# A change to a kernel

A Trainium2 kernel in raw Bass. Each change is traced through the code before it is run; then its result is given, and at the end why.

## The inputs

From the reference program:

~~~python
D_MODEL = 1024
BATCH = 1
SEQ = 256
DEPTH = 2
GRID_W = 64
CTX_LEN = 256
RMS_EPS = 1e-6
ROPE_BASE = 10000.0
FNET_GROUPS = 4
FNET_GROUP_DIM = 64
FNET_WIDTH = FNET_GROUPS * FNET_GROUP_DIM
NA_HEADS = 12
NA_HEAD_DIM = 64
NA_WIDTH = NA_HEADS * NA_HEAD_DIM
NA_KH = 8
NA_KW = 16
NA_KEYW = 2 * NA_KW
NA_NCB = GRID_W // NA_KW
AB_IN = FNET_WIDTH + 3 * NA_WIDTH
AB_OUT = FNET_WIDTH + NA_WIDTH
RET_HEADS = 4
RET_DK = D_MODEL // RET_HEADS
RET_DV = 2 * RET_DK
RET_QK = RET_HEADS * RET_DK
RET_V = RET_HEADS * RET_DV
RET_IN = 2 * RET_QK + 2 * RET_V
RET_CHUNK = 128
N_EXPERTS = 16
N_GROUPS = 4
EXPERTS_PER_GROUP = N_EXPERTS // N_GROUPS
TOP_K = 2
D_EXPERT = D_MODEL // 2
DEPTH_2 = 1
EPS = 1e-6
ATTN_GROUPS = ((128, 1), (512, 4), (2048, 16))
N_GROUPS_2 = 3
HEADS_PER_GROUP = 8
HEAD_DIM = 64
ATTN_WIDTH = HEADS_PER_GROUP * HEAD_DIM
N_ATTN_HEADS = N_GROUPS_2 * HEADS_PER_GROUP
ATTN_QKV_COLS = N_GROUPS_2 * 3 * ATTN_WIDTH
NUM_BUCKETS = 32
REL_MAX_DISTANCE = 1024
def setup_inputs(seed=0):
    out = dict(first_inputs(seed))
    for name, value in second_inputs(seed + 1).items():
        if name != "x":
            out[name + "_2"] = value
    return out
def setup_inputs(seed=0):
    import zlib
    import numpy as np
    out = dict(_drawn_inputs(seed))
    spreads = {}
    factors = {'na_rpb': 8.0,
     'norm_w_2': 3.946,
     'q_norm_w_2': 8.0,
     'k_norm_w_2': 8.0,
     'rel_bias_2': 3.478,
     'lb_fwd_2': 3.077,
     'lb_bwd_2': 3.207,
     'hg_norm_w_2': 8.0}
    for name, (base, spread) in spreads.items():
        noise = np.random.default_rng([zlib.crc32(name.encode()), seed]).standard_normal(out[name].shape)
        drawn = base * np.exp(spread * noise) if base else spread * noise
        out[name] = jnp.asarray(drawn.astype(out[name].dtype))
    for name, factor in factors.items():
        out[name] = (out[name] * factor).astype(out[name].dtype)
    return out
~~~

## The kernel

This version passes the check below. Parts that the changes do not touch are left out, as marked.

~~~python
from contextlib import ExitStack
import numpy as np
import concourse.bass as bass
from concourse import mybir
F32 = mybir.dt.float32
ALU = mybir.AluOpType
ACT = mybir.ActivationFunctionType
AX = mybir.AxisListType
P = 128
D = 1024
KT = D // P
SEQ = 256
T = 2 * SEQ
CTX, LAT = slice(0, SEQ), slice(SEQ, T)
SLOTS = 3
BLK = 4096
BIG = 1e30
EPS = 1e-6
GRID_W = 64
ROWS = SEQ // GRID_W
NA_H = 12
NA_KH, NA_KW = 8, 16
RPB_W = 2 * NA_KW - 1
RPB_HEAD = (2 * NA_KH - 1) * RPB_W
HD = 64
RET_H = 4
EXPERTS = 16
AT_H = 8
AT_G = 3
GROUPS = ((128, 1), (512, 4), (2048, 16))
BUCKETS = 32
HG = 8
CH = 32
NCH = SEQ // CH
B_ADA = 0
B_MIX = B_ADA + 24
B_MIXO = B_MIX + 5
B_MOE0 = B_MIXO + 2
B_RET = B_MOE0 + 48
B_RETO = B_RET + 12
B_MOE1 = B_RETO + 4
B_Z1 = B_MOE1 + 48
B_IB = B_Z1 + 12
B_Z2 = B_IB + 2
B_V2 = B_Z2 + 7
B_PA = B_V2 + 3
B_PB = B_PA + 1
B_WO = B_PB + 2
N_BLK = B_WO + 2
def columns(*parts):
    at, out = 0, {}
    for name, n in parts:
        out[name] = slice(at, at + n)
        at += n
    return out, at
CST, CST_N = columns(("ident", P), ("ones", P), ("ones64", P), ("flip", P), ("flip64", P), ("tie", 16))
CA, CA_N = columns(("dft64", 2 * P), ("cos", 2 * SEQ), ("msin", 2 * SEQ), ("keep8", GRID_W), ("shut8", GRID_W))
CB, CB_N = columns(("rcos", SEQ), ("rsin", SEQ), ("ctx_f", 2 * SEQ), ("ctx_b", 2 * SEQ), ("lat_f", 2 * SEQ),
                   ("lat_b", 2 * SEQ), ("twice", 2 * SEQ))
CC, CC_N = columns(("runs", SEQ), ("mask_f", P), ("mask_b", P), ("onehot", 511), ("shut8", 511))
SM, SM_N = columns(("c2", 2 * KT), ("ada_b", 96), ("norm_g", 4 * KT), ("final_g", KT), ("norm_w2", KT),
# ... lines 62 to 69 left out
def constants():
    f = np.float32
    i128 = np.arange(P)
    cst = np.zeros((P, CST_N), f)
# ... lines 74 to 76 left out
    cst[:, CST["ones64"]] = same64
    cst[:, CST["flip"]] = np.eye(P)[::-1]
    cst[:, CST["flip64"]] = same64 * (i128[:, None] % HD + i128[None] % HD == HD - 1)
    cst[:, CST["tie"]] = (np.arange(4)[None, :] < np.arange(4)[:, None]).reshape(1, 16)
    ca = np.zeros((P, CA_N), f)
    w64 = 2 * np.pi * np.outer(np.arange(64), np.arange(64)) / 64
    same = (i128[:, None] // 64 == i128[None] // 64)
    ca[:, CA["dft64"]] = np.concatenate([np.tile(np.cos(w64), (2, 2)) * same, np.tile(np.sin(w64), (2, 2)) * same], 1)
# ... lines 85 to 116 left out
    sel = np.zeros((EXPERTS, EXPERTS, P), f)
    sel[np.arange(EXPERTS), np.arange(EXPERTS)] = 1
    return dict(cst=cst, ca=ca, cb=cb, cc=cc, sel=sel.reshape(EXPERTS, EXPERTS * P))
def build(nc, w_all, h0, smalls, rpb, cst_d, ca_d, cb_d, cc_d, sel_d, toep_d, out_d, dbg=None):
    ctx = ExitStack()
    with ctx:
        def sb(name, cols):
            return ctx.enter_context(nc.sbuf_tensor(name, [P, cols], F32))
        def sem(name):
            return ctx.enter_context(nc.semaphore(name))
        ps = ctx.enter_context(nc.psum_tensor("ps", [P, 8, 512], F32))
        ring = sb("ring", SLOTS * BLK)
        hT = sb("hT", KT * T)[:, :].rearrange("p (k t) -> p k t", k=KT)
        XT = sb("XT", KT * T)[:, :].rearrange("p (k t) -> p k t", k=KT)
        cst = sb("cst", CST_N)
        sm = sb("sm", SM_N)
        c2s = sb("c2s", 2 * KT)
        modc = sb("modc", 2 * 96)[:, :].rearrange("p (l m s) -> p l m s", l=2, s=2)
# ... lines 135 to 138 left out
        tick = ctx.enter_context(nc.sbuf_tensor("tick", [P, 32], mybir.dt.bfloat16))
        arena = sb("arena", 30400)
        def area(at, cols):
            assert at + cols <= 30400
            return arena[:, at:at + cols]
        ident = cst[:, CST["ident"]]
        ones = cst[:, CST["ones"]]
        ones64 = cst[:, CST["ones64"]]
        flip, flip64 = cst[:, CST["flip"]], cst[:, CST["flip64"]]
# ... lines 148 to 158 left out
        silu_b = area(12288, 1024).rearrange("p (b t) -> p b t", b=2)
        gated = area(13312, 1024).rearrange("p (b t) -> p b t", b=2)
        hid = area(14336, 2048).rearrange("p (m t) -> p m t", m=4)
        sel = area(16384, 2048).rearrange("p (e m) -> p e m", e=EXPERTS)
        rt = area(18432, 1024)
        gateT = area(19456, 512)
        qR = area(0, 2048).rearrange("p (h ab t) -> p h ab t", h=4, ab=2)
        kR = area(2048, 4096).rearrange("p (h ab t) -> p h ab t", h=4, ab=2)
        vR = area(6144, 8192).rearrange("p (t c) -> p t c", t=4)
        gR = area(14336, 4096).rearrange("p (m t) -> p m t", m=16)
# ... lines 169 to 197 left out
        probsT2 = area(0, 768).rearrange("p (k q) -> p k q", k=6)
        ir2 = area(768, 1024).rearrange("p (b t) -> p b t", b=2)
        stat2 = area(1792, 64)
        ld_cst, ld_sm, ld_h, ld_rpb, ld_ca, ld_cb, ld_cc, ld_sel = map(sem, (
            "ld_cst", "ld_sm", "ld_h", "ld_rpb", "ld_ca", "ld_cb", "ld_cc", "ld_sel"))
        ld_bias2 = [sem(f"ld_bias2{j}") for j in range(2)]
        w_full = [sem(f"w_full{j}") for j in range(SLOTS)]
# ... lines 205 to 207 left out
        res_done = sem("res_done")
        dve_step, act_step = sem("dve_step"), sem("act_step")
# ... lines 210 to 215 left out
        rt_mm, rt_sig, gate_ready, gT_mm, gT_ev, gb_mm, gb_ev = map(sem, (
            "rt_mm", "rt_sig", "gate_ready", "gT_mm", "gT_ev", "gb_mm", "gb_ev"))
        up1, up3, silu_rdy, gated_rdy, hid_rdy, dn_mm, dn_free = map(sem, (
            "up1", "up3", "silu_rdy", "gated_rdy", "hid_rdy", "dn_mm", "dn_free"))
        rp_mm, rp_ev, rope_done, lg_ready, dk_arg, dk_exp, dk_rdy, rs_mm, rs_rdy, ro_mm, ro_ev, rn_mm, rn_std, rn_rdy = \
            map(sem, ("rp_mm", "rp_ev", "rope_done", "lg_ready", "dk_arg", "dk_exp", "dk_rdy", "rs_mm", "rs_rdy",
                      "ro_mm", "ro_ev", "rn_mm", "rn_std", "rn_rdy"))
        y_mm, y_ev = sem("y_mm"), sem("y_ev")
# ... lines 224 to 234 left out
        def slot(n, pattern=None, **kw):
            s = ring[:, (n % SLOTS) * BLK:(n % SLOTS + 1) * BLK]
            return s.rearrange(pattern, **kw) if pattern else s
        NORM_COLS = [(0, T), (0, T), (0, T), (SEQ, T), (SEQ, T), (SEQ, T)]
        NA_UNITS = [(seg, h, q) for seg in (1, 0) for h in range(NA_H) for q in range(2)]
        AT_UNITS = [(h, q) for h in range(AT_H) for q in range(2)]
        def na_q(seg, q):
            return slice(seg * SEQ + q * P, seg * SEQ + (q + 1) * P)
        def half(h):
            return slice(HD * (h % 2), HD * (h % 2) + HD)
        block = ctx.enter_context(nc.Block())
        @block.sync
        def _(sp):
            sp.dma_start(sm[:, :], smalls).then_inc(ld_sm, 16)
            for j in range(SLOTS):
                sp.dma_start(slot(j), w_all[j]).then_inc(w_full[j], 16)
                if j == 0:
                    sp.dma_start(cst[:, :], cst_d).then_inc(ld_cst, 16)
                    sp.dma_start(hT, h0).then_inc(ld_h, 16)
            with sp.Fori(0, (N_BLK - SLOTS) // SLOTS) as i:
                for j in range(SLOTS):
                    sp.wait_ge(w_free, i * SLOTS + j + 1)
                    sp.dma_start(slot(j), w_all[i * SLOTS + SLOTS + j]).then_inc(w_full[j], 16)
            for n in range(N_BLK - (N_BLK - SLOTS) % SLOTS, N_BLK):
                sp.wait_ge(w_free, n - SLOTS + 1)
                sp.dma_start(slot(n), w_all[n]).then_inc(w_full[n % SLOTS], 16)
            sp.wait_ge(yo_ev, KT)
            sp.dma_start(out_d, XT[:, :, LAT]).then_inc(out_done, 16)
            sp.wait_ge(out_done, 16)
        @block.gpsimd
        def _(pool):
            pool.dma_start(ca, ca_d).then_inc(ld_ca, 16)
            for layer in range(2):
                pool.wait_ge(res_done, 2 * layer + 1)
                pool.dma_start(sel[0:EXPERTS], sel_d).then_inc(ld_sel, 16)
                pool.wait_ge(res_done, 2 * layer + 2)
                if layer == 0:
                    pool.dma_start(cb, cb_d).then_inc(ld_cb, 16)
            pool.dma_start(cc, cc_d).then_inc(ld_cc, 16)
            pool.wait_ge(tz_rdy, 1)
            pool.dma_start(toep_d, toep[0:24, :]).then_inc(tz_st, 16)
            pool.wait_ge(tz_st, 16)
            pool.wait_ge(hg_done, HG)
            for h in range(AT_H):
                if h >= 2:
                    pool.wait_ge(at_s, 2 * (h - 1))
                for q in range(2):
                    pool.dma_start(bias2[:, h % 2, q], bass.AP(
                        tensor=toep_d.tensor, offset=h * 512 + P - P * q,
                        ap=[[1, P], [AT_H * 512, AT_G], [1, SEQ]])).then_inc(ld_bias2[h % 2], 16)
        @block.tensor
        def _(pe):
            def arrive(n):
                pe.wait_ge(w_full[n % SLOTS], 16 * (n // SLOTS + 1))
            def chain(out, pairs):
                for i, (a, b) in enumerate(pairs):
                    last = nc.tensor.matmul(out, a, b, start=(i == 0), stop=(i == len(pairs) - 1))
                return last
            def release():
                nc.tensor.matmul(ps[0:32, 7, 0:2], tick[:, 0:32], tick[:, 0:2], start=True, stop=True).then_inc(w_free, 1)
            def norm(i):
                a, b = NORM_COLS[i]
                for k in range(KT):
                    pe.wait_ge(nm_sq, KT * i + k + 1)
                    last = nc.tensor.matmul(ps[:, 7, 0:b - a], ones, XT[:, k, a:b], start=(k == 0), stop=(k == KT - 1))
                last.then_inc(nm_ms, 1)
            def router(layer):
                tts = range(4) if layer == 0 else range(2)
                t0 = 0 if layer == 0 else SEQ
                w = sm[:, SM["router_w"]].rearrange("p (k e) -> p k e", k=KT)
                for tt in tts:
                    last = chain(ps[:, 0, tt * 16:tt * 16 + 16],
                                 [(XT[:, k, t0 + tt * P:t0 + (tt + 1) * P], w[:, k]) for k in range(KT)])
                last.then_inc(rt_mm, 1)
                pe.wait_ge(gate_ready, layer + 1)
                for tt in tts:
                    last = nc.tensor.matmul(ps[0:16, 1, tt * P:(tt + 1) * P], rt[:, tt * 16:tt * 16 + 16], ident,
                                            start=True, stop=True)
                last.then_inc(gT_mm, 1)
                pe.wait_ge(gT_ev, layer + 1)
                pe.wait_ge(ld_sel, 16 * (layer + 1))
                n = len(tts) * P
                for e in range(EXPERTS):
                    if e >= 4:
                        pe.wait_ge(gb_ev, EXPERTS * layer + e - 3)
                    nc.tensor.matmul(ps[:, 2 + e % 4, 0:n], sel[0:EXPERTS, e], gateT[0:EXPERTS, 0:n],
                                     start=True, stop=True).then_inc(gb_mm, 1)
                pe.wait_ge(gb_ev, EXPERTS * (layer + 1))
            def experts(layer):
                base = B_MOE0 if layer == 0 else B_MOE1
                t0, n = (0, T) if layer == 0 else (SEQ, SEQ)
                pe.sem_inc(hid_rdy, 2)
# ... lines 327 to 331 left out
                def arrive_e(e, n):
                    pe.wait_ge(w_full[n % SLOTS], e * 16 + 16 * (n // SLOTS + 1))
# ... lines 334 to 441 left out
            norm(1)
            pe.wait_ge(nm_x, 2 * KT)
            router(0)
            experts(0)
            norm(2)
            pe.wait_ge(nm_x, 3 * KT)
            unit = 0
# ... lines 449 to 494 left out
            norm(3)
            pe.wait_ge(nm_x, 4 * KT)
            router(1)
            experts(1)
            norm(4)
            norm(5)
            pe.wait_ge(nm_tmp, 6 * KT)
# ... lines 502 to 642 left out
        def _(act):
            def norm_in(i):
                a, b = NORM_COLS[i]
                if i == 0:
                    act.wait_ge(ld_h, 16)
                elif i < 5:
                    act.wait_ge(res_done, i)
                else:
                    act.wait_ge(nm_tmp, 5 * KT)
                for k in range(KT):
                    nc.scalar.activation(XT[:, k, a:b], hT[:, k, a:b], ACT.Square).then_inc(nm_sq, 1)
                act.wait_ge(nm_ms, i + 1)
                nc.scalar.activation(inv_rms[:, 0:b - a], ps[:, 7, 0:b - a], ACT.Sqrt, bias=eps_col, scale=1.0 / D).then_inc(nm_std, 1)
            def norm_out(i):
                a, b = NORM_COLS[i]
                act.wait_ge(mod_ready, i // 2 + 1)
                for k in range(KT):
                    act.wait_ge(nm_tmp, KT * i + k + 1)
                    for seg in range(a // SEQ, 2):
                        part = XT[:, k, seg * SEQ:(seg + 1) * SEQ]
                        last = nc.scalar.activation(part, part, ACT.Identity, scale=gains[:, i, k, seg:seg + 1],
                                                    bias=modc[:, i // 2, 24 * (i % 2) + k, seg:seg + 1])
                    last.then_inc(nm_x, 1)
            def router(layer):
                nt = 4 if layer == 0 else 2
                act.wait_ge(rt_mm, layer + 1)
                nc.scalar.activation(rt[:, 64:64 + 16 * nt], ps[:, 0, 0:16 * nt], ACT.Sigmoid).then_inc(rt_sig, 1)
                act.wait_ge(gT_mm, layer + 1)
                nc.scalar.activation(gateT[0:EXPERTS, 0:nt * P], ps[0:EXPERTS, 1, 0:nt * P], ACT.Copy).then_inc(gT_ev, 1)
                for e in range(EXPERTS):
                    act.wait_ge(gb_mm, EXPERTS * layer + e + 1)
                    nc.scalar.activation(Gt[:, e, 0:nt * P], ps[:, 2 + e % 4, 0:nt * P], ACT.Copy).then_inc(gb_ev, 1)
            def experts(layer):
                n = T if layer == 0 else SEQ
                with act.Fori(0, EXPERTS) as e:
                    for m in range(4):
                        act.wait_ge(up1, e * 4 + (4 * EXPERTS * layer + m + 1))
                        nc.scalar.activation(silu_b[:, m % 2, 0:n], ps[:, 2 * (m % 2), 0:n], ACT.Silu).then_inc(silu_rdy, 1)
            for r in range(ROWS):
# ... lines 682 to 707 left out
            for i in range(len(NA_UNITS) + 2):
# ... lines 709 to 723 left out
                if i >= 2:
# ... lines 725 to 727 left out
                    nc.scalar.activation(XT[half(h), 2 + h // 2, na_q(seg, q)], ps[half(h), 5 + u % 2, 0:P],
                                         ACT.Copy).then_inc(na_ev, 1)
            norm_in(1)
            norm_out(1)
            router(0)
            experts(0)
            norm_in(2)
            norm_out(2)
            nc.scalar.activation(dec_t[:, 0:8], sm[:, SM["decay"]], ACT.Exp).then_inc(lg_ready, 1)
# ... lines 737 to 771 left out
            norm_in(3)
            norm_out(3)
            router(1)
            experts(1)
            norm_in(4)
            norm_in(5)
            act.wait_ge(lb_s, 1)
# ... lines 779 to 839 left out
        def _(dve):
            steps = [0]
            def link(ins):
                steps[0] += 1
                ins.then_inc(dve_step, 1)
                dve.wait_ge(dve_step, steps[0])
            def norm(i):
                a, b = NORM_COLS[i]
                r = inv_rms[:, 0:b - a]
                dve.wait_ge(nm_std, i + 1)
                link(nc.vector.reciprocal(r, r))
                for k in range(KT):
                    if i < 4:
                        nc.vector.tensor_tensor(XT[:, k, a:b], hT[:, k, a:b], r, ALU.mult).then_inc(nm_tmp, 1)
                    else:
                        g = sm[:, SM["final_g" if i == 4 else "norm_w2"]][:, k:k + 1]
                        nc.vector.scalar_tensor_tensor((hT if i == 4 else XT)[:, k, a:b], hT[:, k, a:b], g, r,
                                                       ALU.mult, ALU.mult).then_inc(nm_tmp, 1)
            def rank(src, out, q):
                bj = src.unsqueeze(2).broadcast_to([P, q, 4, 4])
                bi = src.unsqueeze(3).broadcast_to([P, q, 4, 4])
                gt = rt[:, 192:192 + 16 * q].rearrange("p (q i j) -> p q i j", q=q, i=4)
                eq = rt[:, 448:448 + 16 * q].rearrange("p (q i j) -> p q i j", q=q, i=4)
                tie = cst[:, CST["tie"]].unsqueeze(1).broadcast_to([P, q, 16])
                nc.vector.tensor_tensor(gt, bj, bi, ALU.is_gt)
                link(nc.vector.tensor_tensor(eq, bj, bi, ALU.is_equal))
                eqf = rt[:, 448:448 + 16 * q].rearrange("p (q x) -> p q x", q=q)
                link(nc.vector.tensor_tensor(eqf, eqf, tie, ALU.mult))
                link(nc.vector.tensor_tensor(eqf, eqf, rt[:, 192:192 + 16 * q].rearrange("p (q x) -> p q x", q=q), ALU.add))
                link(nc.vector.tensor_reduce(out, eq, AX.X, ALU.add))
            def router(layer):
                nt = 4 if layer == 0 else 2
                q = 4 * nt
                scores = rt[:, 64:64 + 16 * nt]
                biased = rt[:, 128:128 + 16 * nt]
                rk = rt[:, 704:704 + 4 * q]
                gs, grk, den = rt[:, 768:768 + q], rt[:, 800:800 + q], rt[:, 832:832 + nt]
                val = rt[:, 896:896 + 4 * q]
                v3 = lambda x: x.rearrange("p (q j) -> p q j", j=4)
                dve.wait_ge(rt_sig, layer + 1)
                link(nc.vector.tensor_tensor(biased.rearrange("p (t e) -> p t e", t=nt), scores.rearrange("p (t e) -> p t e", t=nt),
                                             sm[:, SM["router_b"]].unsqueeze(1).broadcast_to([P, nt, 16]), ALU.add))
                rank(v3(biased), v3(rk), q)
                link(nc.vector.tensor_scalar(rk, rk, 1.5, None, ALU.is_lt))
                link(nc.vector.tensor_tensor(val, rk, biased, ALU.mult))
                link(nc.vector.tensor_reduce(gs, v3(val), AX.X, ALU.add))
                rank(v3(gs), v3(grk), nt)
                link(nc.vector.tensor_scalar(grk, grk, 0.5, None, ALU.is_lt))
                link(nc.vector.tensor_tensor(v3(rk), v3(rk), grk.unsqueeze(2).broadcast_to([P, q, 4]), ALU.mult))
                link(nc.vector.tensor_tensor(val, rk, scores, ALU.mult))
                link(nc.vector.tensor_reduce(den, val.rearrange("p (t e) -> p t e", t=nt), AX.X, ALU.add))
                link(nc.vector.reciprocal(den, den))
                nc.vector.tensor_tensor(rt[:, 0:16 * nt].rearrange("p (t e) -> p t e", t=nt), val.rearrange("p (t e) -> p t e", t=nt),
                                        den.unsqueeze(2).broadcast_to([P, nt, 16]), ALU.mult).then_inc(gate_ready, 1)
            def experts(layer):
                t0, n = (0, T) if layer == 0 else (SEQ, SEQ)
                u0, d0 = 4 * EXPERTS * layer, 8 * EXPERTS * layer
                dc = (8 * EXPERTS + 2) * layer + 2
                for k in range(KT):
                    last = nc.vector.memset(acc[:, k, 0:n], 0.0)
                link(last)
                dve.wait_ge(gb_ev, EXPERTS * (layer + 1))
                with dve.Fori(0, EXPERTS) as e:
                    for m in range(4):
                        dve.wait_ge(up3, e * 4 + (u0 + m + 1))
                        nc.vector.tensor_tensor(gated[:, m % 2, 0:n], ps[:, 2 * (m % 2) + 1, 0:n],
                                                Gt[:, bass.ds(e, 1), 0:n].rearrange("p e t -> p (e t)"), ALU.mult).then_inc(gated_rdy, 1)
                        dve.wait_ge(gated_rdy, e * 4 + (u0 + m + 1))
                        dve.wait_ge(silu_rdy, e * 4 + (u0 + m + 1))
                        nc.vector.tensor_tensor(hid[:, m, 0:n], gated[:, m % 2, 0:n], silu_b[:, m % 2, 0:n],
                                                ALU.mult).then_inc(hid_rdy, 1)
                    for m in range(8):
                        dve.wait_ge(dn_mm, e * 8 + (d0 + m + 1))
                        nc.vector.tensor_tensor(acc[:, m, 0:n], acc[:, m, 0:n], ps[:, 4 + m % 2, 0:n], ALU.add).then_inc(dn_free, 1)
                dve.wait_ge(dn_free, dc + 8 * EXPERTS)
                for m in range(KT):
                    for seg in range(t0 // SEQ, 2):
                        part = hT[:, m, seg * SEQ:(seg + 1) * SEQ]
                        last = nc.vector.scalar_tensor_tensor(part, acc[:, m, seg * SEQ - t0:(seg + 1) * SEQ - t0],
                                                              modc[:, layer, 40 + m, seg:seg + 1], part, ALU.mult, ALU.add)
                last.then_inc(res_done, 1)
# ... lines 921 to 939 left out
                        gains[:, n], modc[:, layer, 24 * j + 8:24 * j + 16], 1.0,
                        sm[:, SM["norm_g"]][:, KT * n:KT * (n + 1)].unsqueeze(2).broadcast_to([P, KT, 2]), ALU.add, ALU.mult)
                last.then_inc(mod_ready, 1)
            dve.wait_ge(ld_h, 16)
            norm(0)
            for i in range(len(NA_UNITS) + 1):
                if i < len(NA_UNITS):
# ... lines 947 to 959 left out
            for m in range(8):
                dve.wait_ge(mo_mm, m + 1)
                for seg in range(2):
                    part = hT[:, m, seg * SEQ:(seg + 1) * SEQ]
                    last = nc.vector.scalar_tensor_tensor(part, ps[:, m % 4, seg * SEQ:(seg + 1) * SEQ],
                                                          modc[:, 0, 16 + m, seg:seg + 1], part, ALU.mult, ALU.add)
                last.then_inc(mo_ev if m < 7 else res_done, 1)
            norm(1)
            router(0)
            experts(0)
            norm(2)
            dve.wait_ge(lg_ready, 1)
            nc.vector.tensor_scalar(dec_t[:, 8:16], dec_t[:, 0:8], -1.0, 1.0, ALU.mult, ALU.add).then_inc(lg_ready, 1)
            dve.wait_ge(lg_ready, 3)
            link(nc.vector.tensor_scalar(dec_t[:, 24:32], dec_t[:, 8:16], -1.0, 1.0, ALU.mult, ALU.add))
# ... lines 975 to 1017 left out
            for m in range(8):
                dve.wait_ge(y_mm, m + 1)
                nc.vector.scalar_tensor_tensor(hT[:, m, LAT], ps[:, m % 4, 0:SEQ], modc[:, 1, 16 + m, 1:2], hT[:, m, LAT],
                                               ALU.mult, ALU.add).then_inc(y_ev if m < 7 else res_done, 1)
            norm(3)
            router(1)
            experts(1)
            norm(4)
            dve.wait_ge(nm_tmp, 5 * KT)
            norm(5)
# ... lines 1028 to 1066 left out
            def gla_keys(h):
                for d in range(2):
                    if h:
                        dve.wait_ge(K_used, 2 * (h - 1) + d + 1)
                    K = zf[:, d]
# ... lines 1072 to 1086 left out
            for h in range(HG):
# ... lines 1088 to 1092 left out
                F, B = ps[:, 2 * (h % 2)], ps[:, 2 * (h % 2) + 1]
# ... lines 1094 to 1145 left out
def columns_of(v):
    return np.ascontiguousarray(v.reshape(-1, P).T)
# ... lines 1148 to 1151 left out
def kernel(**inputs):
# ... lines 1153 to 1156 left out
    for layer in range(2):
# ... lines 1158 to 1161 left out
        w1 = a["moe_w1"][layer].reshape(EXPERTS, KT, P, 512).transpose(0, 2, 1, 3).reshape(EXPERTS, P, BLK)
        w3 = a["moe_w3"][layer].reshape(EXPERTS, KT, P, 512).transpose(0, 2, 1, 3).reshape(EXPERTS, P, BLK)
        w2 = a["moe_w2"][layer].reshape(EXPERTS, 4, P, D).transpose(0, 2, 1, 3).reshape(EXPERTS, P, BLK)
# ... lines 1165 to 1172 left out
    w2 = weight_blocks(a["w_in_2"][0], D, 512)
# ... lines 1174 to 1178 left out
    w_all = np.concatenate(blocks)
    h0 = np.concatenate([a["ctx"][0], a["x"][0]]).T.reshape(KT, P, T).transpose(1, 0, 2)
# ... lines 1181 to 1185 left out
    smalls = np.concatenate([
# ... lines 1187 to 1189 left out
        rows(a["ret_decay"]), np.tile(a["q_norm_w_2"][0].T, (2, 1)), np.tile(a["k_norm_w_2"][0].T, (2, 1)), lb,
# ... lines 1191 to 1195 left out
    nc = bacc.Bacc("TRN2", target_bir_lowering=False, num_devices=1)
    args = {k: nc.dram_tensor(k, v.shape, F32, kind="ExternalInput").ap() for k, v in arrays.items()}
    args["toep_d"] = nc.dram_tensor("toep_d", (24, 512), F32, kind="Internal").ap()
    args["out_d"] = nc.dram_tensor("out_d", (P, KT, SEQ), F32, kind="ExternalOutput").ap()
    build(nc, **args)
    r = run(nc, [arrays], core_ids=[0])
    return r.results[0]["out_d"].transpose(1, 0, 2).reshape(D, SEQ).T[None]
~~~

## The check

Each version is built for the chip and then run in the instruction-level simulator with its race detector on. The run must end, and the outputs must be finite and agree with the reference within bounds. A version can fail by a data race, a semaphore race, a deadlock, NaN or inf, wrong values, a read of memory that it has not written, or a refusal by the build. The simulator fills memory that was never written with NaN and refuses most reads of bytes that still belong to an earlier tile. The race detector takes semaphore waits and drains, with what follows from them, as order. Queue order serves between TensorE's matmuls and transposes, except in the row-tile case below; on another engine it does not order a compute instruction's write after an earlier compute instruction's read, whatever the distance. It also counts as data races, when nothing orders them, two engines on one PSUM bank and 32-partition quadrant, reads included; two matmuls from different row tiles of one tiling mode into one bank and quadrant; and two Pool instructions in which different Q7 cores both read or both write the same 16 partitions, the cores being counted from each operand's start partition. A wait on an engine's compute instruction covers its earlier compute instructions. Most reads of SBUF or PSUM bytes last written under another tensor's name are refused, padding included.

## Change 1, to the kernel above

~~~diff
--- before.py
+++ after.py
@@ -3,6 +3,9 @@
 import concourse.bass as bass
 from concourse import mybir
 F32 = mybir.dt.float32
+BF16 = mybir.dt.bfloat16
+I32 = mybir.dt.int32
+U32 = mybir.dt.uint32
 ALU = mybir.AluOpType
 ACT = mybir.ActivationFunctionType
 AX = mybir.AxisListType
@@ -53,7 +56,7 @@
         out[name] = slice(at, at + n)
         at += n
     return out, at
-CST, CST_N = columns(("ident", P), ("ones", P), ("ones64", P), ("flip", P), ("flip64", P), ("tie", 16))
+CST, CST_N = columns(("ident", P), ("ones", P), ("ones64", P), ("flip", P), ("flip64", P), ("tri", P), ("iota", P), ("tie", 16), ("tok", 8), ("row1", 16))
 CA, CA_N = columns(("dft64", 2 * P), ("cos", 2 * SEQ), ("msin", 2 * SEQ), ("keep8", GRID_W), ("shut8", GRID_W))
 CB, CB_N = columns(("rcos", SEQ), ("rsin", SEQ), ("ctx_f", 2 * SEQ), ("ctx_b", 2 * SEQ), ("lat_f", 2 * SEQ),
                    ("lat_b", 2 * SEQ), ("twice", 2 * SEQ))
@@ -77,6 +80,10 @@
     cst[:, CST["ones64"]] = same64
     cst[:, CST["flip"]] = np.eye(P)[::-1]
     cst[:, CST["flip64"]] = same64 * (i128[:, None] % HD + i128[None] % HD == HD - 1)
+    cst[:, CST["tri"]] = i128[:, None] < i128[None]
+    cst[:, CST["iota"]] = i128[None]
+    cst[:, CST["tok"]] = np.stack([np.tile(i128[:, None], (1, 4)), np.tile(np.arange(4)[None], (P, 1))], -1).reshape(P, 8)
+    cst[:, CST["row1"]] = P * np.arange(EXPERTS)[None] + 1
     cst[:, CST["tie"]] = (np.arange(4)[None, :] < np.arange(4)[:, None]).reshape(1, 16)
     ca = np.zeros((P, CA_N), f)
     w64 = 2 * np.pi * np.outer(np.arange(64), np.arange(64)) / 64
@@ -117,7 +124,7 @@
     sel = np.zeros((EXPERTS, EXPERTS, P), f)
     sel[np.arange(EXPERTS), np.arange(EXPERTS)] = 1
     return dict(cst=cst, ca=ca, cb=cb, cc=cc, sel=sel.reshape(EXPERTS, EXPERTS * P))
-def build(nc, w_all, h0, smalls, rpb, cst_d, ca_d, cb_d, cc_d, sel_d, toep_d, out_d, dbg=None):
+def build(nc, w_all, h0, smalls, rpb, cst_d, ca_d, cb_d, cc_d, sel_d, toep_d, xtok_d, y_d, out_d):
     ctx = ExitStack()
     with ctx:
         def sb(name, cols):
@@ -159,9 +166,19 @@
         silu_b = area(12288, 1024).rearrange("p (b t) -> p b t", b=2)
         gated = area(13312, 1024).rearrange("p (b t) -> p b t", b=2)
         hid = area(14336, 2048).rearrange("p (m t) -> p m t", m=4)
-        sel = area(16384, 2048).rearrange("p (e m) -> p e m", e=EXPERTS)
+        sel = area(21504, 2048).rearrange("p (e m) -> p e m", e=EXPERTS)
         rt = area(18432, 1024)
         gateT = area(19456, 512)
+        xtok = area(0, 4096).rearrange("p (t c) -> p t c", t=4)
+        slots = area(4096, 4096).bitcast(BF16).rearrange("p (t e s) -> p t e s", t=4, e=EXPERTS)
+        xg = area(8192, 2048).rearrange("p (b c) -> p b c", b=2)
+        xeT = area(10240, 2048).rearrange("p (b k s) -> p b k s", b=2, k=KT)
+        es = area(12288, 1024).rearrange("p (b f) -> p b f", b=2)
+        eh = area(13312, 1024).rearrange("p (b f) -> p b f", b=2)
+        ehT = area(14336, 1024).rearrange("p (b k s) -> p b k s", b=2, k=4)
+        ey = area(15360, 2048).rearrange("p (b c) -> p b c", b=2)
+        cg = area(0, 8192).rearrange("p (w t c) -> p w t c", w=2, t=4)
+        rt2 = area(19968, 512)
         qR = area(0, 2048).rearrange("p (h ab t) -> p h ab t", h=4, ab=2)
         kR = area(2048, 4096).rearrange("p (h ab t) -> p h ab t", h=4, ab=2)
         vR = area(6144, 8192).rearrange("p (t c) -> p t c", t=4)
@@ -198,6 +215,10 @@
         probsT2 = area(0, 768).rearrange("p (k q) -> p k q", k=6)
         ir2 = area(768, 1024).rearrange("p (b t) -> p b t", b=2)
         stat2 = area(1792, 64)
+        slot_tok = ctx.enter_context(nc.sbuf_tensor("slot_tok", [P, EXPERTS], I32))
+        tok_row = ctx.enter_context(nc.sbuf_tensor("tok_row", [P, 8], I32))
+        fullest = ctx.enter_context(nc.sbuf_tensor("fullest", [P, 1], I32))
+        tok_bf = ctx.enter_context(nc.sbuf_tensor("tok_bf", [P, 8], BF16))
         ld_cst, ld_sm, ld_h, ld_rpb, ld_ca, ld_cb, ld_cc, ld_sel = map(sem, (
             "ld_cst", "ld_sm", "ld_h", "ld_rpb", "ld_ca", "ld_cb", "ld_cc", "ld_sel"))
         ld_bias2 = [sem(f"ld_bias2{j}") for j in range(2)]
@@ -217,6 +238,13 @@
             "rt_mm", "rt_sig", "gate_ready", "gT_mm", "gT_ev", "gb_mm", "gb_ev"))
         up1, up3, silu_rdy, gated_rdy, hid_rdy, dn_mm, dn_free = map(sem, (
             "up1", "up3", "silu_rdy", "gated_rdy", "hid_rdy", "dn_mm", "dn_free"))
+        xt_mm, xt_ev, x_st, sel_rdy, pos_mm, full_rdy, slots_rdy, ix_mm, ix_rdy = map(sem, (
+            "xt_mm", "xt_ev", "x_st", "sel_rdy", "pos_mm", "full_rdy", "slots_rdy", "ix_mm", "ix_rdy"))
+        f_x, f_xa, f_xd, f_u1, f_u3, f_s, f_h, f_ht, f_he, f_d, f_ya, f_yd, f_cmb, f_cT = map(sem, (
+            "f_x", "f_xa", "f_xd", "f_u1", "f_u3", "f_s", "f_h", "f_ht", "f_he", "f_d", "f_ya", "f_yd", "f_cmb", "f_cT"))
+        f_c = sem("f_c")
+        xg_ld, y_st = ([[sem(f"{n}{i}{j}") for j in range(2)] for i in range(2)] for n in ("xg_ld", "y_st"))
+        c_ld = [sem(f"c_ld{i}") for i in range(2)]
         rp_mm, rp_ev, rope_done, lg_ready, dk_arg, dk_exp, dk_rdy, rs_mm, rs_rdy, ro_mm, ro_ev, rn_mm, rn_std, rn_rdy = \
             map(sem, ("rp_mm", "rp_ev", "rope_done", "lg_ready", "dk_arg", "dk_exp", "dk_rdy", "rs_mm", "rs_rdy",
                       "ro_mm", "ro_ev", "rn_mm", "rn_std", "rn_rdy"))
@@ -242,6 +270,13 @@
             return slice(seg * SEQ + q * P, seg * SEQ + (q + 1) * P)
         def half(h):
             return slice(HD * (h % 2), HD * (h % 2) + HD)
+        def by_load(eng, layer, routed, dense):
+            eng.wait_ge(full_rdy, layer + 1)
+            load = eng.value_load(fullest[0:1, 0:1], min_val=0, max_val=T)
+            with eng.If(load < (1 if layer == 1 else P + 1)):
+                routed(layer)
+            with eng.Else():
+                dense(layer)
         block = ctx.enter_context(nc.Block())
         @block.sync
         def _(sp):
@@ -263,10 +298,28 @@
             sp.wait_ge(out_done, 16)
         @block.gpsimd
         def _(pool):
+            def gather(layer):
+                nt = 4 if layer == 0 else 2
+                pool.wait_ge(ix_rdy, layer + 1)
+                pool.wait_ge(x_st, 64 if layer == 0 else 96)
+                for e in range(EXPERTS):
+                    if e >= 2:
+                        pool.wait_ge(f_x, EXPERTS * layer + e - 1)
+                    pool.indirect_dma_start(xg[:, e % 2], None, xtok_d, bass.IndirectOffsetOnAxis(
+                        ap=slot_tok[:, e:e + 1].bitcast(U32), axis=0)).then_inc(xg_ld[layer][e % 2], 16)
+                for j in range(2):
+                    pool.wait_ge(y_st[layer][j], 128)
+                for t in range(nt):
+                    for w in range(2):
+                        pool.indirect_dma_start(cg[:, w, t], None, y_d, bass.IndirectOffsetOnAxis(
+                            ap=tok_row[:, 4 * w + t:4 * w + t + 1].bitcast(U32), axis=0)).then_inc(c_ld[layer], 16)
+            def ungather(layer):
+                pool.nop()
             pool.dma_start(ca, ca_d).then_inc(ld_ca, 16)
             for layer in range(2):
                 pool.wait_ge(res_done, 2 * layer + 1)
                 pool.dma_start(sel[0:EXPERTS], sel_d).then_inc(ld_sel, 16)
+                by_load(pool, layer, gather, ungather)
                 pool.wait_ge(res_done, 2 * layer + 2)
                 if layer == 0:
                     pool.dma_start(cb, cb_d).then_inc(ld_cb, 16)
@@ -306,6 +359,21 @@
                     last = chain(ps[:, 0, tt * 16:tt * 16 + 16],
                                  [(XT[:, k, t0 + tt * P:t0 + (tt + 1) * P], w[:, k]) for k in range(KT)])
                 last.then_inc(rt_mm, 1)
+                for tt in tts:
+                    if tt >= 2:
+                        pe.wait_ge(xt_ev, 4 * layer + tt - 1)
+                    for k in range(KT):
+                        last = nc.tensor.transpose(ps[:, 1 + 2 * (tt % 2) + k // 4, (k % 4) * P:(k % 4 + 1) * P],
+                                                   XT[:, k, t0 + tt * P:t0 + (tt + 1) * P], ident)
+                    last.then_inc(xt_mm, 1)
+                pe.wait_ge(sel_rdy, layer + 1)
+                chosen = lambda tt: rt[:, 704 + tt * 16:720 + tt * 16]
+                for tt in tts:
+                    chain(ps[:, 5, tt * 16:tt * 16 + 16],
+                          [(ones, chosen(j)) for j in range(tt)] + [(cst[:, CST["tri"]], chosen(tt))])
+                chain(ps[:, 5, 64:80], [(ones, chosen(j)) for j in tts]).then_inc(pos_mm, 1)
+            def spread_gates(layer):
+                tts = range(4) if layer == 0 else range(2)
                 pe.wait_ge(gate_ready, layer + 1)
                 for tt in tts:
                     last = nc.tensor.matmul(ps[0:16, 1, tt * P:(tt + 1) * P], rt[:, tt * 16:tt * 16 + 16], ident,
@@ -320,6 +388,76 @@
                     nc.tensor.matmul(ps[:, 2 + e % 4, 0:n], sel[0:EXPERTS, e], gateT[0:EXPERTS, 0:n],
                                      start=True, stop=True).then_inc(gb_mm, 1)
                 pe.wait_ge(gb_ev, EXPERTS * (layer + 1))
+            def routed(layer):
+                for s_, n in ((up1, 64), (up3, 64), (hid_rdy, 2), (dn_free, 2), (dn_mm, 128), (gT_mm, 1), (gb_mm, 16)):
+                    pe.sem_inc(s_, n)
+                nt = 4 if layer == 0 else 2
+                c = EXPERTS * layer
+                base = B_MOE0 if layer == 0 else B_MOE1
+                pe.wait_ge(slots_rdy, layer + 1)
+                for e in range(EXPERTS):
+                    last = chain(ps[:, 6, 2 * e:2 * e + 2],
+                                 [(slots[:, t, e], tok_bf[:, 2 * t:2 * t + 2]) for t in range(nt)])
+                last.then_inc(ix_mm, 1)
+                w1, w3 = (slot(base + j, "p (k m) -> p k m", k=KT) for j in range(2))
+                w2 = slot(base + 2, "p (k m) -> p k m", k=4)
+                def arrive_e(e, n):
+                    pe.wait_ge(w_full[n % SLOTS], e * 16 + 16 * (n // SLOTS + 1))
+                def turn_rows(e, j, half_e, first):
+                    pe.wait_ge(xg_ld[layer][j], half_e * 16 + 16)
+                    if not first:
+                        pe.wait_ge(f_xa, e + c)
+                        pe.wait_ge(f_xd, e + c)
+                    for k in range(KT):
+                        last = nc.tensor.transpose(ps[:, k // 4, (k % 4) * P:(k % 4 + 1) * P],
+                                                   xg[:, j, k * P:(k + 1) * P], ident)
+                    last.then_inc(f_x, 1)
+                def turn(e, j, first, last_e, half_e):
+                    some = not (first and j == 0)
+                    pe.wait_ge(f_xa, e + (c + 1))
+                    pe.wait_ge(f_xd, e + (c + 1))
+                    for n, w, bank, free, done in ((0, w1, 2, f_s, f_u1), (1, w3, 3, f_h, f_u3)):
+                        arrive_e(e, base + n)
+                        if some:
+                            pe.wait_ge(free, e + c)
+                        chain(ps[:, bank, :], [(xeT[:, j, k], w[:, k]) for k in range(KT)]).then_inc(done, 1)
+                        release()
+                    if not last_e:
+                        turn_rows(e + 1, 1 - j, half_e + j, False)
+                    pe.wait_ge(f_h, e + (c + 1))
+                    if some:
+                        pe.wait_ge(f_he, e + c)
+                    for k in range(4):
+                        last = nc.tensor.transpose(ps[:, 4, k * P:(k + 1) * P], eh[:, j, k * P:(k + 1) * P], ident)
+                    last.then_inc(f_ht, 1)
+                    arrive_e(e, base + 2)
+                    pe.wait_ge(f_he, e + (c + 1))
+                    for n, free in ((0, f_ya), (1, f_yd)):
+                        if some:
+                            pe.wait_ge(free, e + c)
+                        chain(ps[:, 5 + n, :], [(ehT[:, j, k], w2[:, k, n * 512:(n + 1) * 512]) for k in range(4)]).then_inc(f_d, 1)
+                    release()
+                turn_rows(0, 0, 0, layer == 0)
+                for j in range(2):
+                    turn(j, j, True, False, 0)
+                with pe.Fori(1, EXPERTS // 2 - 1) as i:
+                    for j in range(2):
+                        turn(i * 2 + j, j, False, False, i)
+                for j in range(2):
+                    turn(EXPERTS - 2 + j, j, False, j == 1, EXPERTS // 2 - 1)
+                for m in range(KT):
+                    if m >= 2:
+                        pe.wait_ge(f_cT, KT * layer + m - 1)
+                    for t in range(nt):
+                        if m == 0:
+                            pe.wait_ge(f_cmb, 4 * layer + t + 1)
+                        last = nc.tensor.transpose(ps[:, m % 2, t * P:(t + 1) * P], cg[:, 0, t, m * P:(m + 1) * P], ident)
+                    last.then_inc(f_c, 1)
+            def dense(layer):
+                for s_, n in ((f_x, 16), (f_u1, 16), (f_u3, 16), (f_ht, 16), (f_d, 32), (ix_mm, 1), (f_c, 8)):
+                    pe.sem_inc(s_, n)
+                spread_gates(layer)
+                experts(layer)
             def experts(layer):
                 base = B_MOE0 if layer == 0 else B_MOE1
                 t0, n = (0, T) if layer == 0 else (SEQ, SEQ)
@@ -442,7 +580,7 @@
             norm(1)
             pe.wait_ge(nm_x, 2 * KT)
             router(0)
-            experts(0)
+            by_load(pe, 0, routed, dense)
             norm(2)
             pe.wait_ge(nm_x, 3 * KT)
             unit = 0
@@ -495,7 +633,7 @@
             norm(3)
             pe.wait_ge(nm_x, 4 * KT)
             router(1)
-            experts(1)
+            by_load(pe, 1, routed, dense)
             norm(4)
             norm(5)
             pe.wait_ge(nm_tmp, 6 * KT)
@@ -667,11 +805,49 @@
                 nt = 4 if layer == 0 else 2
                 act.wait_ge(rt_mm, layer + 1)
                 nc.scalar.activation(rt[:, 64:64 + 16 * nt], ps[:, 0, 0:16 * nt], ACT.Sigmoid).then_inc(rt_sig, 1)
+                for tt in range(nt):
+                    act.wait_ge(xt_mm, 4 * layer + tt + 1)
+                    nc.scalar.activation(xtok[:, tt], ps[:, 1 + 2 * (tt % 2):3 + 2 * (tt % 2), :].rearrange("p b c -> p (b c)"),
+                                         ACT.Copy).then_inc(xt_ev, 1)
+                    act.wait_ge(xt_ev, 4 * layer + tt + 1)
+                    act.dma_start(xtok_d[tt * P:(tt + 1) * P], xtok[:, tt]).then_inc(x_st, 16)
+            def routed(layer):
+                for s_, n in ((silu_rdy, 64), (gT_ev, 1), (gb_ev, 16)):
+                    act.sem_inc(s_, n)
+                c = EXPERTS * layer
+                def copy_rows(e, j):
+                    act.wait_ge(f_x, e + (c + 1))
+                    nc.scalar.activation(xeT[:, j, 0:4], ps[:, 0, :].rearrange("p (k s) -> p k s", k=4), ACT.Copy).then_inc(f_xa, 1)
+                def turn(e, j, first, last_e, half_e):
+                    act.wait_ge(f_u1, e + (c + 1))
+                    nc.scalar.activation(es[:, j], ps[:, 2, :], ACT.Silu).then_inc(f_s, 1)
+                    if not last_e:
+                        copy_rows(e + 1, 1 - j)
+                    act.wait_ge(f_d, e * 2 + (2 * c + 1))
+                    if not first:
+                        act.wait_ge(y_st[layer][j], half_e * 16)
+                    nc.scalar.activation(ey[:, j, 0:512], ps[:, 5, :], ACT.Copy).then_inc(f_ya, 1)
+                    act.wait_ge(f_ya, e + (c + 1))
+                    act.wait_ge(f_yd, e + (c + 1))
+                    act.dma_start(y_d[bass.ds(e * P, P)], ey[:, j]).then_inc(y_st[layer][j], 16)
+                copy_rows(0, 0)
+                for j in range(2):
+                    turn(j, j, True, False, 0)
+                with act.Fori(1, EXPERTS // 2 - 1) as i:
+                    for j in range(2):
+                        turn(i * 2 + j, j, False, False, i)
+                for j in range(2):
+                    turn(EXPERTS - 2 + j, j, False, j == 1, EXPERTS // 2 - 1)
+            def dense(layer):
+                for s_, n in ((f_xa, 16), (f_s, 16), (f_ya, 16)):
+                    act.sem_inc(s_, n)
+                nt = 4 if layer == 0 else 2
                 act.wait_ge(gT_mm, layer + 1)
                 nc.scalar.activation(gateT[0:EXPERTS, 0:nt * P], ps[0:EXPERTS, 1, 0:nt * P], ACT.Copy).then_inc(gT_ev, 1)
                 for e in range(EXPERTS):
                     act.wait_ge(gb_mm, EXPERTS * layer + e + 1)
                     nc.scalar.activation(Gt[:, e, 0:nt * P], ps[:, 2 + e % 4, 0:nt * P], ACT.Copy).then_inc(gb_ev, 1)
+                experts(layer)
             def experts(layer):
                 n = T if layer == 0 else SEQ
                 with act.Fori(0, EXPERTS) as e:
@@ -730,7 +906,7 @@
             norm_in(1)
             norm_out(1)
             router(0)
-            experts(0)
+            by_load(act, 0, routed, dense)
             norm_in(2)
             norm_out(2)
             nc.scalar.activation(dec_t[:, 0:8], sm[:, SM["decay"]], ACT.Exp).then_inc(lg_ready, 1)
@@ -772,7 +948,7 @@
             norm_in(3)
             norm_out(3)
             router(1)
-            experts(1)
+            by_load(act, 1, routed, dense)
             norm_in(4)
             norm_in(5)
             act.wait_ge(lb_s, 1)
@@ -885,16 +1061,104 @@
                 link(nc.vector.tensor_reduce(gs, v3(val), AX.X, ALU.add))
                 rank(v3(gs), v3(grk), nt)
                 link(nc.vector.tensor_scalar(grk, grk, 0.5, None, ALU.is_lt))
-                link(nc.vector.tensor_tensor(v3(rk), v3(rk), grk.unsqueeze(2).broadcast_to([P, q, 4]), ALU.mult))
+                nc.vector.tensor_tensor(v3(rk), v3(rk), grk.unsqueeze(2).broadcast_to([P, q, 4]), ALU.mult).then_inc(sel_rdy, 1)
+                dve.wait_ge(sel_rdy, layer + 1)
                 link(nc.vector.tensor_tensor(val, rk, scores, ALU.mult))
                 link(nc.vector.tensor_reduce(den, val.rearrange("p (t e) -> p t e", t=nt), AX.X, ALU.add))
                 link(nc.vector.reciprocal(den, den))
                 nc.vector.tensor_tensor(rt[:, 0:16 * nt].rearrange("p (t e) -> p t e", t=nt), val.rearrange("p (t e) -> p t e", t=nt),
                                         den.unsqueeze(2).broadcast_to([P, nt, 16]), ALU.mult).then_inc(gate_ready, 1)
+                dve.wait_ge(pos_mm, layer + 1)
+                link(nc.vector.tensor_reduce(rt2[:, 448:449], ps[:, 5, 64:80], AX.X, ALU.max))
+                nc.vector.tensor_copy(fullest[:, :], rt2[:, 448:449]).then_inc(full_rdy, 1)
+            def routed(layer):
+                steps.append(steps[0])
+                for s_, n in ((gated_rdy, 64), (hid_rdy, 64), (dn_free, 128)):
+                    dve.sem_inc(s_, n)
+                nt = 4 if layer == 0 else 2
+                c = EXPERTS * layer
+                te = lambda x: x.rearrange("p (t e) -> p t e", t=nt)
+                n16 = 16 * nt
+                chosen, gates = rt[:, 704:704 + n16], rt[:, 0:n16]
+                at, val, top = rt2[:, 0:n16], rt2[:, 64:64 + n16], rt2[:, 128:128 + n16]
+                tmp, tmp2 = rt2[:, 192:192 + n16], rt2[:, 256:256 + n16]
+                rmax, rsum, gmax, gmin = (rt2[:, 320 + 8 * j:320 + 8 * j + nt] for j in range(4))
+                link(nc.vector.scalar_tensor_tensor(at, ps[:, 5, 0:n16], 1.0, chosen, ALU.add, ALU.mult))
+                link(nc.vector.tensor_scalar(at, at, -1.0, None, ALU.add))
+                iota = cst[:, CST["iota"]].unsqueeze(1).broadcast_to([P, EXPERTS, P])
+                for t in range(nt):
+                    last = nc.vector.tensor_tensor(slots[:, t], iota, at[:, 16 * t:16 * t + 16].unsqueeze(2).broadcast_to([P, EXPERTS, P]),
+                                                   ALU.is_equal)
+                last.then_inc(slots_rdy, 1)
+                link(nc.vector.tensor_tensor(te(tmp), te(ps[:, 5, 0:n16]), cst[:, CST["row1"]].unsqueeze(1).broadcast_to([P, nt, 16]), ALU.add))
+                link(nc.vector.tensor_tensor(val, tmp, chosen, ALU.mult))
+                nc.vector.tensor_reduce(rsum, te(val), AX.X, ALU.add)
+                link(nc.vector.tensor_reduce(rmax, te(val), AX.X, ALU.max))
+                nc.vector.tensor_scalar(tok_row[:, 0:nt], rmax, -1.0, None, ALU.add)
+                link(nc.vector.tensor_tensor(te(top), te(val), rmax.unsqueeze(2).broadcast_to([P, nt, 16]), ALU.is_equal))
+                link(nc.vector.tensor_tensor(rsum, rsum, rmax, ALU.subtract))
+                nc.vector.tensor_scalar(tok_row[:, 4:4 + nt], rsum, -1.0, None, ALU.add)
+                link(nc.vector.tensor_tensor(tmp, top, gates, ALU.mult))
+                link(nc.vector.tensor_tensor(tmp2, gates, tmp, ALU.subtract))
+                nc.vector.tensor_reduce(gmax, te(tmp), AX.X, ALU.add)
+                link(nc.vector.tensor_reduce(gmin, te(tmp2), AX.X, ALU.add))
+                dve.wait_ge(ix_mm, layer + 1)
+                pair = ps[:, 6, 0:32].rearrange("p (e h) -> p e h", h=2)
+                link(nc.vector.tensor_copy(rt2[:, 384:416].rearrange("p (e h) -> p e h", h=2), pair))
+                pair = rt2[:, 384:416].rearrange("p (e h) -> p e h", h=2)
+                nc.vector.scalar_tensor_tensor(slot_tok[:, :], pair[:, :, 1], float(P), pair[:, :, 0], ALU.mult,
+                                               ALU.add).then_inc(ix_rdy, 1)
+                def copy_rows(e, j):
+                    dve.wait_ge(f_x, e + (c + 1))
+                    nc.vector.tensor_copy(xeT[:, j, 4:8], ps[:, 1, :].rearrange("p (k s) -> p k s", k=4)).then_inc(f_xd, 1)
+                def turn(e, j, first, last_e, half_e):
+                    dve.wait_ge(f_u3, e + (c + 1))
+                    dve.wait_ge(f_s, e + (c + 1))
+                    nc.vector.tensor_tensor(eh[:, j], es[:, j], ps[:, 3, :], ALU.mult).then_inc(f_h, 1)
+                    if not last_e:
+                        copy_rows(e + 1, 1 - j)
+                    dve.wait_ge(f_ht, e + (c + 1))
+                    nc.vector.tensor_copy(ehT[:, j], ps[:, 4, :].rearrange("p (k s) -> p k s", k=4)).then_inc(f_he, 1)
+                    dve.wait_ge(f_d, e * 2 + (2 * c + 2))
+                    if not first:
+                        dve.wait_ge(y_st[layer][j], half_e * 16)
+                    nc.vector.tensor_copy(ey[:, j, 512:1024], ps[:, 6, :]).then_inc(f_yd, 1)
+                copy_rows(0, 0)
+                for j in range(2):
+                    turn(j, j, True, False, 0)
+                with dve.Fori(1, EXPERTS // 2 - 1) as i:
+                    for j in range(2):
+                        turn(i * 2 + j, j, False, False, i)
+                for j in range(2):
+                    turn(EXPERTS - 2 + j, j, False, j == 1, EXPERTS // 2 - 1)
+                dve.wait_ge(c_ld[layer], 32 * nt)
+                for t in range(nt):
+                    link(nc.vector.tensor_scalar(cg[:, 0, t], cg[:, 0, t], gmax[:, t:t + 1], None, ALU.mult))
+                    nc.vector.scalar_tensor_tensor(cg[:, 0, t], cg[:, 1, t], gmin[:, t:t + 1], cg[:, 0, t], ALU.mult,
+                                                   ALU.add).then_inc(f_cmb, 1)
+                t0 = 0 if layer == 0 else SEQ
+                for m in range(KT):
+                    dve.wait_ge(f_c, KT * layer + m + 1)
+                    for seg in range(t0 // SEQ, 2):
+                        part = hT[:, m, seg * SEQ:(seg + 1) * SEQ]
+                        last = nc.vector.scalar_tensor_tensor(part, ps[:, m % 2, seg * SEQ - t0:(seg + 1) * SEQ - t0],
+                                                              modc[:, layer, 40 + m, seg:seg + 1], part, ALU.mult, ALU.add)
+                    last.then_inc(f_cT if m < KT - 1 else res_done, 1)
+                dve.sem_inc(f_cT, 1)
+                steps.append(steps[0])
+            def dense(layer):
+                for s_, n in ((f_xd, 16), (f_h, 16), (f_he, 16), (f_yd, 16), (f_cT, 8), (f_cmb, 4 if layer == 0 else 2),
+                              (ix_rdy, 1), (slots_rdy, 1)):
+                    dve.sem_inc(s_, n)
+                after, steps[0] = steps.pop(), steps.pop()
+                experts(layer)
+                dve.sem_inc(dve_step, after - steps[0])
+                steps[0] = after
             def experts(layer):
                 t0, n = (0, T) if layer == 0 else (SEQ, SEQ)
                 u0, d0 = 4 * EXPERTS * layer, 8 * EXPERTS * layer
                 dc = (8 * EXPERTS + 2) * layer + 2
+                dve.wait_ge(x_st, 64 if layer == 0 else 96)
                 for k in range(KT):
                     last = nc.vector.memset(acc[:, k, 0:n], 0.0)
                 link(last)
@@ -940,6 +1204,8 @@
                         gains[:, n], modc[:, layer, 24 * j + 8:24 * j + 16], 1.0,
                         sm[:, SM["norm_g"]][:, KT * n:KT * (n + 1)].unsqueeze(2).broadcast_to([P, KT, 2]), ALU.add, ALU.mult)
                 last.then_inc(mod_ready, 1)
+            dve.wait_ge(ld_cst, 16)
+            nc.vector.tensor_copy(tok_bf[:, :], cst[:, CST["tok"]])
             dve.wait_ge(ld_h, 16)
             norm(0)
             for i in range(len(NA_UNITS) + 1):
@@ -966,7 +1232,7 @@
                 last.then_inc(mo_ev if m < 7 else res_done, 1)
             norm(1)
             router(0)
-            experts(0)
+            by_load(dve, 0, routed, dense)
             norm(2)
             dve.wait_ge(lg_ready, 1)
             nc.vector.tensor_scalar(dec_t[:, 8:16], dec_t[:, 0:8], -1.0, 1.0, ALU.mult, ALU.add).then_inc(lg_ready, 1)
@@ -1021,7 +1287,7 @@
                                                ALU.mult, ALU.add).then_inc(y_ev if m < 7 else res_done, 1)
             norm(3)
             router(1)
-            experts(1)
+            by_load(dve, 1, routed, dense)
             norm(4)
             dve.wait_ge(nm_tmp, 5 * KT)
             norm(5)
@@ -1196,6 +1462,8 @@
     nc = bacc.Bacc("TRN2", target_bir_lowering=False, num_devices=1)
     args = {k: nc.dram_tensor(k, v.shape, F32, kind="ExternalInput").ap() for k, v in arrays.items()}
     args["toep_d"] = nc.dram_tensor("toep_d", (24, 512), F32, kind="Internal").ap()
+    args["xtok_d"] = nc.dram_tensor("xtok_d", (T, D), F32, kind="Internal").ap()
+    args["y_d"] = nc.dram_tensor("y_d", (EXPERTS * P, D), F32, kind="Internal").ap()
     args["out_d"] = nc.dram_tensor("out_d", (P, KT, SEQ), F32, kind="ExternalOutput").ap()
     build(nc, **args)
     r = run(nc, [arrays], core_ids=[0])
~~~

### Trace

1. The diff, in order.
- Constants: dtype names. CST gains `tri`, `iota`, `tok`, `row1`.
- Areas: `sel` moves from 16384 to 21504. New views are `xtok`, `slots`, `xg`, `xeT`, `es`, `eh`, `ehT`, `ey`, `cg` and `rt2`, plus tensors `slot_tok`, `tok_row`, `fullest`, `tok_bf`.
- Semaphores: about 34 new ones, among them `xt_mm`, `xt_ev`, `x_st`, `full_rdy` and the `f_*` group.
- `by_load` branches on `fullest`.
- Pool: `gather` and `ungather`, indirect loads from `xtok_d` and `y_d`.
- PE: `router` adds transposes into banks 1-4 and counts into bank 5. `spread_gates` is split out. `routed` and `dense` are added.
- ACT: `router` evacuates the transposes and stores `xtok`. `routed` and `dense` are added; the gate copies move to `dense`.
- DVE: `sel_rdy`, `fullest`, `routed`, `dense`, a wait on `x_st` in `experts`, and `tok_bf`.
- Host: DRAM tensors `xtok_d` and `y_d`.

2. Which branch runs? `load < (1 if layer == 1 else P + 1)`. Layer 1 chooses two experts for each of 256 tokens, 512 choices over 16 experts, so the fullest expert has at least 32. 32 < 1 is false: layer 1 takes `dense` on every input. Layer 0 takes `routed` if the fullest has at most 128. Its mean is 64; the input decides.

3. Do all four engines agree? Each waits `full_rdy >= layer + 1` and loads the same word, written by the DVE `tensor_copy` that carries the increment. The layer 1 rewrite follows PE's and ACT's layer 0 reads through the norms, and Pool's through `ld_cb`. Agreement holds.

4. Do the skipped counts balance? `routed` on PE adds up1 64, up3 64, dn_mm 128, gT_mm 1, gb_mm 16, hid_rdy 2 and dn_free 2. DVE adds gated_rdy 64, hid_rdy 64, dn_free 128. ACT adds silu_rdy 64, gT_ev 1, gb_ev 16. The layer 1 constant dc = 130 + 2 = 132 matches 128 + 2 from layer 0 plus 2 from layer 1. Balanced.

5. Does `steps` survive two bodies? `routed` appends its start S and its end E. `dense` evaluates `after = E`, then `steps[0] = S`. `experts` links once, to S + 1, then `dve.sem_inc(dve_step, E - S - 1)` gives E. Both branches leave the semaphore at E, so later waits hold.

6. Routed turns, layer 0. For e = 0, `turn_rows` waits xg_ld[0] at 16. For e = 2, Pool waits f_x at 1 before refilling xg slot 0. In the middle, e = 6 with half_e = 3, the rows of e = 7 wait xg_ld[1] at 3 * 16 + 16 = 64, the fourth load of that slot. At e = 15 no further rows are turned. Each y_st gets 8 * 16 = 128, the value Pool waits for. `cg` gets 8 loads = 128 = 32 * nt. `release()` runs three times per expert, 48 in all, as the weight ring expects. No stall appears here.

7. `xtok` memory. ACT waits its own `xt_ev` before each store, so the store sees landed data. Pool waits x_st at 64 before gathering, and its later `cg` loads over area 0 follow that wait. In `dense`, DVE waits x_st before clearing `acc`. The places of `acc` and `Gt` are in unprinted lines 148 to 158, so whether ACT's `Gt` copies touch `xtok` is not decided here.

8. New PSUM use in the router. The write is `ps[:, 1 + 2 * (tt % 2) + k // 4, ...]`: tt = 0 uses banks 1 and 2, tt = 1 banks 3 and 4, tt = 2 banks 1 and 2 again, tt = 3 banks 3 and 4. Reuse waits `xt_ev >= 4 * layer + tt - 1`: tt = 2 in layer 0 waits 1, tt = 3 waits 2. Inside the loop, reuse is covered. `if tt >= 2` means layer 1, with tt = 0 and 1 only, has no PE wait on `xt_ev` at all.

9. What next writes bank 1 in layer 0 routed? `turn_rows(0, 0, 0, True)` skips the f_xa and f_xd waits, but waits xg_ld. Pool issued that load after x_st 64, and ACT issued each store after its xt_ev. All four evacuations are therefore ordered before the write. This closes by that chain.

10. What next writes bank 1 in `dense`? `spread_gates` waits `gate_ready >= layer + 1`, then writes `ps[0:16, 1, tt * P:(tt + 1) * P]`. Does that wait, or the preceding `full_rdy`, cover ACT's reading of banks 1 and 2 for tt = 0 in layer 1?
- ACT order: sigmoid with `rt_sig` to 2; wait xt_mm 5; copy out of banks 1 and 2 with xt_ev to 5; store; wait xt_mm 6; copy out of banks 3 and 4 with xt_ev to 6.
- DVE waits `rt_sig >= 2`, attached to the sigmoid before those copies, then does its own arithmetic and increments sel_rdy and gate_ready. It then waits pos_mm, a PE increment, and raises full_rdy. It never waits xt_ev or x_st before full_rdy; its x_st wait is inside `experts`, after the branch.
- PE waits sel_rdy 2, full_rdy 2 and gate_ready 2. All lead back to rt_sig and PE itself. The earlier `nm_x` wait precedes the copies.
Nothing orders the ACT read of bank 1, partitions 0-127, before the PE write of bank 1, partitions 0-15. The next PE wait on ACT, `gT_ev`, follows the write.

11. Does usual timing count as order? DVE's long linked chain probably finishes after the copies, but no semaphore carries that. The Trainium skill's PSUM page says two engines on one bank and quadrant collide and that accesses need semaphore guards by bank and quadrant. If `dense` also runs in layer 0, the tt = 2 read of banks 1 and 2 (xt_ev 3) is open too, since PE waited only for 2.

12. `sel` when layer 0 is routed. Its load increments ld_sel to 16, but `pe.wait_ge(ld_sel, ...)` stands only in `spread_gates`, which is skipped. Layer 1 issues a second load into area 21504-23552 with no wait on the first's completion. Pool's waits concern other transfers, and the Trainium skill's DMA page says that placing two DMAs on one queue or engine is no substitute for waiting on the first one's completion semaphore. This may be a second unordered pair, depending on the branch.

13. Other new operands. `slots` and `tok_bf` are both bf16, with indices up to 127 and 3 exact. GpSimd addresses only SBUF and DRAM. `xeT` copies split banks 0 and 1 between ACT and DVE. The DVE `at` product reads only bank 5 from PSUM. `tok_bf` is written long before use, its copy covered by later DVE waits. The combined write into `cg` carries f_cmb, which PE waits before transposing. No refusal or unwritten read follows from these lines.

14. Ranking. The bank 1 conflict between ACT's layer 1 evacuation and PE's gate transpose lacks order on every input, because layer 1 is always dense. The `sel` pair depends on layer 0's load. Counts and branch agreement look sound. The forecast is that the race detector reports a data race, on PSUM bank 1 or on `sel`.

Verdict before the run: it fails with a data race (chance of passing: 8 in 100).

### Result

The version failed with a data race.

~~~text
PsumBankConflict: PSUM bank conflict (core 0): PE WRITE(ps) and the earlier Activation READ(ps) both use PSUM bank 1, partitions 0-31, and nothing orders them: the earlier instruction is Activation instruction #432 and engine PE is only synchronized with Activation instructions through #431.
Prior Instruction I-6142 : ACT Activation wait:S[xt_mm]>=5 out=[dt.float32@arena_set:[[30400, 128], [1, 1024]]] in=[dt.float32@ps_set+512:[[4096, 128], [1, 1024]], 0, 1, 0] func=ActivationFunctionType.Copy  update:S[xt_ev]++1
Current Instruction I-3647 :  PE Matmult wait:S[gate_ready]>=2 out=[dt.float32@ps_set+512:[[4096, 16], [1, 128]]] in=[dt.float32@cst_set:[[936, 128], [1, 128]], dt.float32@arena_set+18432:[[30400, 128], [1, 16]]] start_tensor_calc=True stop_tensor_calc=True tile_size=(128, 32) tile_position=(0, 0) 
~~~

## Trying a fix

Step 10 found this fault: I-6142 is the layer 1 ACT copy for `xt_mm` 5, and I-3647 is the first gate matmul of `spread_gates`, held only by `gate_ready` 2. The repair must make PE wait for the evacuations there; step 12's `sel` load gets a Pool wait too.

~~~diff
--- before.py
+++ after.py
@@ -301,4 +301,5 @@
             def gather(layer):
                 nt = 4 if layer == 0 else 2
+                pool.wait_ge(ld_sel, 16 * (layer + 1))
                 pool.wait_ge(ix_rdy, layer + 1)
                 pool.wait_ge(x_st, 64 if layer == 0 else 96)
@@ -376,4 +377,5 @@
                 tts = range(4) if layer == 0 else range(2)
                 pe.wait_ge(gate_ready, layer + 1)
+                pe.wait_ge(xt_ev, 4 * layer + len(tts))
                 for tt in tts:
                     last = nc.tensor.matmul(ps[0:16, 1, tt * P:(tt + 1) * P], rt[:, tt * 16:tt * 16 + 16], ident,
~~~

ACT raises `xt_ev` to 4 in layer 0 and to 6 in layer 1, exactly the new waits, and its copies need nothing that PE issues later, so no deadlock follows. The `ld_sel` wait puts the first `sel` load before the gathers and so before all later users of its area. A hidden overlap in the left-out arena lines, or another fault late in layer 1, remains the main risk. Chance of passing: 77 in 100.

The patched version passed the check.

The pass confirms that the wait on `xt_ev` orders the gate matmuls behind ACT's copies, and it cures that fault; the patched version was not run on a chip. The count asks for one copy more than bank 1 needs: the last copy in either layer reads banks 3 and 4. The `ld_sel` hunk was not tested alone. "held only by `gate_ready` 2" holds for the matmul's own wait; PE had also passed `sel_rdy` and `full_rdy` at 2.

## Why change 1 failed

Accesses by two engines to one PSUM bank and 32-partition quadrant must be ordered, reads included: the check states it, and the Trainium skill's PSUM page asks for a semaphore guard there. Before the change PE wrote the same bank at the same place, but ACT had no transpose copies there. If the accesses overlap on a chip, it raises `PSUM_COLLISION` and colliding reads mostly return wrong data. DVE's chain, however long it runs, does not order ACT's copies before PE's write.

The trace in hindsight. Step 10 decided the case, and its account holds. The result bears out step 2 for layer 1. Layer 0 likely ran routed, since a dense layer 0 would leave the tt = 2 copy open, as step 11 says, and no earlier conflict was reported.

The message does not name step 12's `sel` pair. By the Trainium skill's DMA page, two DMAs from one queue are not ordered without the completion semaphore. In the patched version `gather` waits for the first load when layer 0 is routed; a dense layer 0 already waits for it in `spread_gates`. Both loads bring the same bytes from `sel_d`. Step 7 left the places of `acc` and `Gt` open, as those lines are left out.

To carry over. When new copies out of PSUM are added before existing matmuls that reuse the bank, follow each wait of those matmuls to the exact instruction that raises it, for every branch and for the shortest loop, where a wait guarded by `if tt >= 2` never runs.
